# Conditioned bidirectional gated linear-attention mixer followed by a gated convolutional FFN

A Trainium2 kernel in Tile, and a series of changes to it. Each change is traced through the code, then its result is given.

`mixer_scan` walks two groups, eight heads and three units of three 128-token tiles. Each `unit` runs matmuls on high and low float32r halves on the tensor engine, sigmoids and copies on ScalarE, and elementwise work on VectorE, and returns `part_t`, `part_s`, `part_k` and `part_o`, which the `section` of the following units executes. The per-tile results go to the DRAM tiles `stash`, while the generator `rest` computes the remaining conditioning rows into `m_rows`. `mixer_out` then walks the tiles downward from `NT - 2` to 0 with the backward state `Sb`, and the FFN follows. Tracked reads and writes of tiles, together with the release of pool slots, order the engines and DMAs.

## The inputs

The reference program's inputs, by name, type and shape:

~~~text
x: float32 [1, 2048, 1024]
c: float32 [1, 1024]
ctx: float32 [1, 256, 1024]
c_ctx: float32 [1024]
w_ada: float32 [1, 1024, 6144]
b_ada: float32 [1, 6144]
norm_g: float32 [1, 2, 1024]
hg_w_in: float32 [1, 1024, 5120]
hg_lb_logits: float32 [2, 2, 1024]
hg_gnorm: float32 [1, 128]
hg_w_out: float32 [1, 1024, 1024]
lru_w_in: float32 [0, 1024, 2048]
lru_conv_w: float32 [0, 4, 1024]
lru_conv_b: float32 [0, 1024]
lru_wa: float32 [0, 2, 4, 256, 256]
lru_ba: float32 [0, 2, 1024]
lru_wx: float32 [0, 2, 4, 256, 256]
lru_bx: float32 [0, 2, 1024]
lru_lambda: float32 [0, 2, 1024]
lru_w_out: float32 [0, 1024, 1024]
ffn_w_up: float32 [1, 1024, 5632]
ffn_conv_w: float32 [1, 3, 5632]
ffn_conv_b: float32 [1, 5632]
ffn_w_down: float32 [1, 2816, 1024]
final_g: float32 [1024]
~~~

## The kernel

This version passes the check below. Parts that the changes do not touch are left out, as marked.

~~~python
import numpy as np
from contextlib import ExitStack
import concourse.bass as bass
import concourse.tile as tile
import concourse.bacc as bacc
from concourse import mybir
from concourse.bass_utils import run_bass_kernel_spmd
F32 = mybir.dt.float32
F32R = mybir.dt.float32r
BF16 = mybir.dt.bfloat16
U32 = mybir.dt.uint32
AF = mybir.ActivationFunctionType
OP = mybir.AluOpType
AX = mybir.AxisListType
PSUM = bass.MemoryType.PSUM
DRAM = bass.MemoryType.DRAM
D = 1024
T = 2048
TC = 256
NH = 8
KT = 8
NT = T // 128
FF = 2816
NFF = FF // 128
EPS = 1e-6
HALF = T // 2
HT = NT // 2
HJ = HT // 2
V_C, V_CC, V_NG, V_LB, V_GN, V_BA, V_N = 0, 8, 16, 32, 64, 65, 113
V_CW, V_CB = 0, 132
V_CN = 176
GROUPS = (
# ... lines 33 to 35 left out
UN = 384
NSC = 3
NS = 12
SEG = 33
BY_DOT = (2, 4, 6, 7)
ORDER = """
# ... lines 42 to 48 left out
def body(ctx, tc, a, out):
    nc = tc.nc
    pe, act, dve, pool, sp = nc.tensor, nc.scalar, nc.vector, nc.gpsimd, nc.sync
    cst = ctx.enter_context(tc.tile_pool(name="cst", bufs=1))
    dr = ctx.enter_context(tc.tile_pool(name="dr", bufs=1, space=DRAM))
    m_rows = [dr.tile([1, D], F32, name=f"m_row{i}") for i in range(4)]
    stash = [dr.tile([128, 2, NH, 2, 128], F32, name=f"stash{i}") for i in range(NT)]
    lat_d = [dr.tile([128, D], F32, name=f"lat{i}") for i in range(NT)]
    vec = cst.tile([128, V_N], F32, name="vec")
    sp.dma_start(vec, a["vecs"])
    ident = cst.tile([128, 128], F32, name="ident")
# ... lines 60 to 62 left out
    def small(name, shape=(128, 8), dt=F32):
        return cst.tile(list(shape), dt, name=name)
    mhalf = small("mhalf", (128, 16))
    pool.memset(mhalf, -0.5)
    def rms_scale(dst, ss, n, width):
        dve.tensor_scalar(dst, ss, 1.0 / width, EPS, OP.mult, OP.add)
        pool.tensor_tensor(dst, dst, mhalf[:, 0:n], OP.pow)
    def split(h, l, src):
        act.activation(h, src, AF.Copy)
        dve.tensor_tensor(l, src, h.bitcast(F32), OP.subtract)
# ... lines 73 to 79 left out
    def pool_(stack, name, bufs=1, **kw):
        return stack.enter_context(tc.tile_pool(name=name, bufs=bufs, reuse_waits="tile", **kw))
    def is_late(h, t):
        return h == NH - 1 and t == NT - 1
    def transpose4(xt, g, psp, tag, bufs):
        tp = psp.tile([128, 4, 128], F32, name="tp", tag=tag, bufs=bufs)
        for j in range(4):
            k = g * 4 + j
            pe.transpose(tp[:, j, :], xt[:, k * 128:(k + 1) * 128], ident)
        return tp
    def transpose_mod(xt, hm, g, psp, A, B, tag, bufs, on_act):
        modulate(transpose4(xt, g, psp, tag, bufs), hm, g, A, B, on_act)
# ... lines 92 to 103 left out
    Sf = hp.tile([128, NH, 128], F32, name="Sf")
    Sb = hp.tile([128, NH, 128], F32, name="Sb")
# ... lines 106 to 111 left out
    PLACE = {("h", 0): 0, ("l", 0): 1, ("h", 1): 2, ("l", 1): 3, ("l", 2): 4, ("h", 2): 5}
    parts = {}
    def place(i, shape, dt, name):
        return (hq if i == 5 else hp).tile(shape, dt, name=name, tag=f"place{i}", bufs=1)
    def part(v, u):
        if (v, u) not in parts:
            parts[v, u] = place(PLACE[v, u], [128, KT, UN], F32R, f"h{v}{u}")
        return parts[v, u]
    def g_tiles(p):
        return [p.tile([128, KT, 128], F32R, name=n, tag=n, bufs=1) for n in ("gh", "gl")]
    class Hidden:
        def __init__(self, u, unit, xp, ps, x=None):
            self.u, self.unit, self.xp, self.ps, self.x = u, unit, xp, ps, x
            self.sq = []
            self.nc = 128 * sum(t < 0 for t in GROUPS[unit // 3][unit % 3])
        def load(self):
            if self.x is None:
                self.x = self.xp.tile([128, KT, UN], F32, name="xT", tag="xT")
            sp.dma_start(self.x, a["xt"][self.unit])
# ... lines 131 to 136 left out
        def sums(self, i):
            q = self.sq[0]
            for i, j, n in (((0, 2, 2),), ((4, 6, 2),), ((0, 4, 2), (0, 1, 1)))[i]:
                dve.tensor_tensor(q[:, i:i + n], q[:, i:i + n], q[:, j:j + n], OP.add)
        def scales(self):
            self.total()
            self.root()
            self.spread0()
        def total(self):
            self.zs = z = self.ps.tile([128, NSC, 2], F32, name="zs", tag="tr")
# ... lines 147 to 149 left out
        def root(self):
            rs = self.xp.tile([128, NSC], F32, name="rsx", tag="rsx", bufs=2)
            rms_scale(rs, self.zs[:, :, 0], NSC, D)
            self.rs = rs
        def spread0(self):
            self.dg = self.xp.tile([128, NSC, 128], F32, name="dg", tag="dg")
            diag(self.dg, self.rs)
        def spread(self):
            z = self.ps.tile([128, 1, UN], F32, name="zr", tag="tr")
            pe.matmul(z[:, 0], ones, self.dg.rearrange("p s n -> p (s n)"), start=True, stop=True)
            self.z = z
        def scaled(self, g):
            x = self.x[:, g * 4:g * 4 + 4]
            dve.tensor_tensor(x, x, self.z.to_broadcast([128, 4, UN]), OP.mult)
# ... lines 164 to 169 left out
        def high(self, ks):
            act.activation(part("h", self.u)[:, ks], self.x[:, ks], AF.Copy)
        def low(self, ks):
            dve.tensor_tensor(part("l", self.u)[:, ks], self.x[:, ks],
                              part("h", self.u)[:, ks].bitcast(F32), OP.subtract)
        def pairs(self):
# ... lines 176 to 180 left out
            return [lambda k=k: pair(k) for k in range(0, KT, 2)]
        def steps(self):
            return [lambda: (self.load(), self.squares(0), self.squares(1)),
                    lambda: [self.sums(i) for i in range(3)], self.scales,
                    lambda: (self.spread(), self.scaled(0), self.scaled(1))] + self.pairs()
    def diag(dst, w):
        n = w.shape[-1]
        dve.tensor_tensor(dst, ident.rearrange("p (o n) -> p o n", o=1).to_broadcast([128, n, 128]),
                          w[..., None].to_broadcast([128, n, 128]), OP.mult)
    def load_w(h, ty, wh, wl):
        raw = rawp.tile([128, D], F32, name="raw", tag="raw")
        sp.dma_start(raw, a["w_in"][h, ty])
        split(wh, wl, raw.rearrange("p (k n) -> p k n", k=KT))
    def head_tiles():
        feat = [tuple(wp.tile([128, KT, 128], F32R, name=n, tag=n) for n in ("wh", "wl"))
                for _ in range(2)]
        return feat, *[wp.tile([128, KT, 384], F32R, name=n, tag=n, bufs=1) for n in ("vh", "vl")]
    def type_parts(w, ty):
        if 1 <= ty <= 2:
            return w[0][ty - 1]
        i = 2 if ty == 0 else ty - 3
        return [v[:, :, i * 128:(i + 1) * 128] for v in w[1:]]
    def load_head(h):
        w = head_tiles()
        for ty in (1, 2, 0, 3, 4):
            load_w(h, ty, *type_parts(w, ty))
        return w
    def begin(xp, ps):
# ... lines 209 to 217 left out
        def piece(j):
            for i in range(2):
                blocks[j, i] = t = p0.tile([128, D], F32, name="wada", tag="wada", bufs=12)
                sp.dma_start(t, a["ada"][j, i])
        def raw_w(*types):
            for ty in types:
                raws[ty] = p0.tile([128, D], F32, name="wada", tag="wada", bufs=12)
                sp.dma_start(raws[ty], a["w_in"][0, ty])
        def high_w(ty):
            raws[ty] = raws[ty].rearrange("p (k n) -> p k n", k=KT)
            act.activation(type_parts(w, ty)[0], raws[ty], AF.Copy)
        def low_w(ty):
            wh, wl = type_parts(w, ty)
            dve.tensor_tensor(wl, raws[ty], wh.bitcast(F32), OP.subtract)
# ... lines 232 to 244 left out
        mx = p0.tile([128, 16], F32, name="mx")
        e2 = p0.tile([128, 2, 16], F32, name="e2")
        eb = p0.tile([128, 32], F32, name="eb")
        pool.memset(eb, float(np.e))
        bp = p0.tile([128, 8], F32, name="bp")
        acc = p0.tile([128, 2, 8], F32, name="dot")
        dgs = place(2, [128, 16, 128], F32, "dgs")
        silrow = xp.tile([128, 2, D], F32, name="silrow", tag="xT")
        spread = [ps.tile([128, 512], F32, name="z", tag=t, bufs=n)
# ... lines 254 to 256 left out
        def diag_s(q):
            qs = slice(q * 4, q * 4 + 4)
            diag(dgs[:, qs], sil[:, qs])
        def spread_s(q):
            qs = slice(q * 4, q * 4 + 4)
            pe.matmul(spread[q], ones, dgs[:, qs].rearrange("p s n -> p (s n)"),
                      start=True, stop=True)
        def copy_s(q):
            act.activation(silrow[:, q // 2, q % 2 * 512:(q % 2 + 1) * 512], spread[q], AF.Copy)
# ... lines 266 to 276 left out
        def by_pe(j, i):
            z = ps.tile([128, 2, 64], F32, name="z", tag="sc", bufs=3)
# ... lines 279 to 283 left out
        def dot(j, m):
            junk = xp.tile([128, D], F32, name="junk", tag="acc")
            dve.scalar_tensor_tensor(junk, blocks[j, 1], 1.0, silrow[:, m], OP.mult, OP.mult,
                                     accum_out=acc[:, m, j:j + 1])
        z2 = {}
        def ada(j, i):
            z2[j, i] = by_pe(j, i)
        def shift(j):
            act.activation(B1[:, :, j], z2.pop((j, 0)), AF.Identity,
                           bias=vec[:, V_BA + j:V_BA + j + 1])
        def scale(j):
            act.activation(A1[:, :, j], acc[:, :, j] if j in BY_DOT else z2.pop((j, 1)),
                           AF.Identity, bias=bp[:, j:j + 1], scale=ng[:, j:j + 1])
        zs = []
        first = [n for n in ORDER if n in [f"g{k}" for k in range(KT)]]
        def gates(k):
            if not zs:
                zs.extend(ps.tile([128, UN], F32, name="z", tag="pj", bufs=3) for _ in range(2))
# ... lines 302 to 340 left out
    def gate_row(g, i, bias_col, p=rawp):
        sp.dma_start(g, m_rows[i].to_broadcast([128, D]))
        b = p.tile([128, D], F32, name="raw", tag="raw")
        sp.dma_start(b, a["b_ada"][:, bias_col:bias_col + D].to_broadcast([128, D]))
        dve.tensor_tensor(g, g, b, OP.add)
    wos = {}
    def w_out_part(v, k):
        if (v, k) not in wos:
            if k < 6:
                keys = [(v, k // 3 * 3 + i) for i in range(3)]
                p = PLACE[v, k // 3]
            else:
                keys = [("h", 6), ("h", 7), ("l", 6)]
                p = 4
            w = place(p, [128, 3, D], F32R, "wo")
            wos.update({key: w[:, i] for i, key in enumerate(keys)})
        return wos[v, k]
    rest_of_wo = []
    def mixer_scan():
# ... lines 360 to 371 left out
        def mask(name):
            m = fix.tile([128, 4, 32], F32, name=name)
            pool.memset(m, 1.0)
            return m
        def causal(m, back):
            s = -1 if back else 1
            pool.affine_select(out=m, in_=m, pattern=[[32 * s, 4], [s, 32]],
                               compare_op=OP.is_ge, fill=0.0, base=0, channel_multiplier=-s)
        def by_two(m):
            return m.rearrange("p (a c) b -> p c a b", c=2)
# ... lines 382 to 397 left out
        d1 = fix.tile([128, NS, SEG], BF16, name="d1")
        pool.memset(d1, 0.0)
        pool.memset(d1[:, :, 0:1], 1.0)
        Fs = [fix.tile([128, 2, NS, SEG], F32, name=f"F{i}") for i in range(2)]
        ABs = [[fix.tile([128, 128], F32, name=f"AB{i}{d}") for d in range(2)] for i in range(NSC)]
        TBs = [fix.tile([128, 4, NSC, 4], F32, name=f"TB{i}") for i in range(2)]
        TXs = [fix.tile([128, NSC, 4], F32, name=f"TX{i}") for i in range(2)]
# ... lines 405 to 410 left out
        count = {"F": 0}
        def mm3(o, sh, sl, mh, ml):
            for k in range(KT):
                pe.matmul(o, sh[:, k], mh[:, k], start=k == 0, stop=False)
                pe.matmul(o, sh[:, k], ml[:, k], start=False, stop=False)
                pe.matmul(o, sl[:, k], mh[:, k], start=False, stop=k == KT - 1)
        def unit(h, w, u, tiles, section, todo, begun=None, pace=6, keep=True):
# ... lines 418 to 425 left out
            F = Fs[slot]
            n_todo = len(todo)
            def fill(m=1):
                done[0] += m
                while todo and (n_todo - len(todo)) * pace < done[0] * n_todo:
                    todo.pop(0)()
            done = [0]
            for d in range(2):
                if begun:
                    z = begun[d]
                else:
                    z = ps.tile([128, UN], F32, name="z", tag="pj", bufs=3)
                    mm3(z, *feat[d], vh, vl)
                zv = z.rearrange("p (c t) -> p c t", t=32)
                act.activation(F[:, d, :, 1:SEG], zv if d else zv[:, :, 31::-1], AF.Sigmoid)
                j = d * NH + h
                dve.tensor_scalar(F[:, d, :, 1:SEG], F[:, d, :, 1:SEG],
                                  oml[:, j:j + 1], lb[:, j:j + 1], OP.mult, OP.add)
                if d:
                    for f in section:
                        f()
                fill(1 + d)
            v = gp.tile([128, NSC, 128], F32, name="v", tag="v", bufs=2)
            sts, qts = {}, {}
            def values(s, n):
                z = ps.tile([128, n], F32, name="z", tag="pj", bufs=3)
                c = slice(s * 128, (s + 1) * 128)
                mm3(z, vh[:, :, c], vl[:, :, c], wvh[:, :, 0:n], wvl[:, :, 0:n])
                if n > 256:
                    qt = gp.tile([128, 128], F32, name="qt", tag="qt", bufs=1)
                    act.activation(qt, z[:, 256:], AF.Copy)
                    qts[s] = qt
                act.activation(v[:, s], z[:, 0:128], AF.Copy)
                st = late
                if not is_late(h, tiles[s]):
                    st = gp.tile([128, 3, 128], F32, name="st", tag="st", bufs=6)
                act.activation(st[:, 1], z[:, 128:256], AF.Sigmoid)
                dve.tensor_tensor(st[:, 1], z[:, 128:256], st[:, 1], OP.mult)
                sts[s] = st
            def ctx_values():
                z = ps.tile([128, s0, 128], F32, name="z", tag="pj", bufs=3)
                mm3(z, wvh[:, :, 0:128], wvl[:, :, 0:128], vh[:, :, 0:s0 * 128],
                    vl[:, :, 0:s0 * 128])
                vt = gp.tile([128, s0, 128], F32, name="vt", tag="kt", bufs=3)
                act.activation(vt, z, AF.Copy)
                return vt
            q = gp.tile([128, nq], F32, name="q", tag="q", bufs=2)
            if s0:
                qz = ps.tile([128, nq], F32, name="qz", tag="tr")
                for s in range(s0, NSC):
                    values(s, 384)
                    fill(1)
                vt = ctx_values()
                for s in range(s0, NSC):
                    pe.transpose(qz[:, (s - s0) * 128:(s - s0 + 1) * 128], qts[s], ident)
                fill(1)
            else:
                qz = ps.tile([128, nq], F32, name="z", tag="pj", bufs=3)
                mm3(qz, wvh[:, :, 256:384], wvl[:, :, 256:384], vh, vl)
            act.activation(q, qz, AF.Sigmoid)
            dve.tensor_tensor(q, qz, q, OP.mult)
            if not s0:
                fill(2)
            S = gp.tile([128, 2, NS, SEG], F32, name="S", tag="S")
# ... lines 490 to 493 left out
            ke = gp.tile([128, 2, NS, 32], F32, name="ke", tag="ke", bufs=2)
# ... lines 495 to 501 left out
            rt = gp.tile([128, 2, NS], F32, name="rt", tag="rt", bufs=2)
            dve.reciprocal(rt[:, :, lat], S[:, :, lat, 32])
            qp = gp.tile([128, 3, NS, 32], F32, name="qp", tag="qp", bufs=2)
# ... lines 505 to 508 left out
            TB, TX = TBs[slot], TXs[slot]
            sd = gp.tile([128, 2, NSC], F32, name="sd", tag="sd", bufs=2)
# ... lines 511 to 523 left out
            def scaled(dst, src, w):
                w = w[..., None].to_broadcast(list(w.shape) + [32])
                dve.tensor_tensor(dst, src, w, OP.mult)
            def seg(x):
                return x.rearrange("p (s g) t -> p s g t", g=4)[:, s0:]
            TBf = TB.rearrange("p r s g -> p r (s g)")
            kd = gp.tile([128, 2, NS, 32], F32, name="kd", tag="kd")
            scaled(kd, ke, TBf[:, 1:3])
            qi = gp.tile([128, 2, NS, 32], F32, name="qi", tag="qi", bufs=2)
            scaled(qi[:, :, lat], qp[:, 0:2, lat], TBf[:, 0:4:3, lat])
            far = seg(qp[:, 2])
            scaled(far[:, :, 0::2], seg(qp[:, 1])[:, :, 0:2], TX[:, s0:, 0::2])
            scaled(far[:, :, 1::2], seg(qp[:, 0])[:, :, 2:4], TX[:, s0:, 1::2])
            def walk(x, *ap):
                return bass.AP(tensor=x.tensor, offset=x.offset, ap=[list(x.ap[0]), *ap])
            def every_other(x, n, odd):
                return walk(x[:, 0, g0 + odd], [(NS + 1 - 2 * odd) * n, 2],
                             [2 * n, (NS - g0) // 2], [1, n])
            kx = gp.tile([128, NS, 32], F32, name="kx", tag="kx", bufs=2)
            act.activation(kx[:, g0:].rearrange("p (a c) t -> p c a t", c=2),
                           every_other(ke, 32, 0), AF.Copy)
            for x, odd in ((ke, 1), (qp, 0)):
                w = every_other(rt[..., None], 1, odd).to_broadcast([128, 2, (NS - g0) // 2, 32])
                x = every_other(x, 32, odd)
                dve.tensor_tensor(x, x, w, OP.mult)
            if not s0:
                for s in range(NSC):
                    values(s, 256)
                    fill(1)
            fill(len(todo))
            kts, ats, before = [], {}, {}
            def ways(s):
                return [d for d in range(2) if tiles[s] != (NT - 1, 0)[d]]
            def part_t():
                if s0:
                    z = ps.tile([128, s0, 128], F32, name="z", tag="pj", bufs=3)
                    for s in range(s0):
                        pe.transpose(z[:, s], vt[:, s], ident)
                    act.activation(v[:, 0:s0], z, AF.Copy)
                two = ps.tile([128, 2, 2, 128], F32, name="tr", tag="tr")
                one = ps.tile([128, 2, 128], F32, name="tr", tag="kv")
                for s, tr in enumerate((two[:, 0], two[:, 1], one)):
                    for d in ways(s):
                        pe.transpose(tr[:, d], kd[:, d, 4 * s:4 * s + 4], ident)
                    kt = gp.tile([128, 2, 128], F32, name="kt", tag="kt", bufs=3)
                    ds = slice(ways(s)[0], ways(s)[-1] + 1)
                    act.activation(kt[:, ds], tr[:, ds], AF.Copy)
                    kts.append(kt)
                for s in range(s0, NSC):
                    qb = qi[:, 1, 4 * s:4 * s + 4].rearrange("p g t -> p (g t)")
                    if is_late(h, tiles[s]):
                        pool.tensor_copy(late[:, 3], qb)
                    else:
                        sp.dma_start(stash[tiles[s]][:, 0, h, 1], qb)
            def part_s(s, sc):
                g4 = slice(4 * s, 4 * s + 4)
# ... lines 580 to 584 left out
                at = gp.tile([128, 128], F32, name="at", tag="at", bufs=3)
# ... lines 586 to 593 left out
            def part_k():
                two = ps.tile([128, 2, 2, 128], F32, name="kv", tag="tr")
                one = ps.tile([128, 2, 128], F32, name="kv", tag="kv")
# ... lines 597 to 600 left out
                if s0:
                    kb = gp.tile([128, s0, 128], F32, name="kb", tag="st", bufs=6)
# ... lines 603 to 606 left out
                for s, (t, kv) in enumerate(zip(tiles, kvs)):
                    if s >= s0 and t:
                        act.activation(sts[s][:, 2], kv[:, 1], AF.Copy)
                        if not is_late(h, t):
                            q_ = act if h == NH - 1 and t > NT - 4 else sp
                            q_.dma_start(stash[t][:, 0, h, 0], sts[s][:, 2])
                    before[s] = forward.get(h)
                    if t == NT - 1:
                        continue
                    S_ = Sf[:, h]
                    if s < NSC - 1 or keep:
                        S_ = gp.tile([128, 128], F32, name="Sx", tag="Sx", bufs=4)
                    if before[s] is None:
                        dve.tensor_copy(S_, kv[:, 0])
                    else:
# ... lines 622 to 624 left out
            def part_o(s, o):
                pe.matmul(o, qi[:, 0, 4 * s:4 * s + 4], before[s], start=True, stop=False)
                pe.matmul(o, ats[s], v[:, s], start=False, stop=True)
                t, st = tiles[s], sts[s]
                act.activation(st[:, 0], o, AF.Copy)
                if not is_late(h, t):
                    q_ = act if h == NH - 1 and t > NT - 4 else sp
                    q_.dma_start(stash[t][:, 1, h], st[:, 0:2])
            lats = range(s0, NSC)
            return part_t, [(s, part_s) for s in lats], part_k, [(s, part_o) for s in lats]
        def section(outs, turn=None, scores=(), values=None, banks=None):
            banks = {} if banks is None else banks
            def bank(s):
                if s not in banks:
                    banks[s] = ps.tile([128, 4, 128], F32, name="sc", tag="sc", bufs=3)
                return banks[s]
            steps = [lambda s=s, f=f: f(s, bank(s)[:, 3]) for s, f in outs]
            if turn:
                steps.append(turn)
                steps += [lambda s=s, f=f: f(s, bank(s)) for s, f in scores]
                steps.append(values)
            return steps
        def ada_rest():
            for i in range(4):
                acc = xp.tile([128, D], F32, name="acc", tag="acc")
                c = i * D
                for k in range(KT):
                    raw = rawp.tile([128, D], F32, name="raw", tag="raw")
                    sp.dma_start(raw, a["w_ada"][k * 128:(k + 1) * 128, c:c + D])
                    if k == 0:
                        dve.tensor_scalar(acc, raw, sil[:, k:k + 1], None, OP.mult)
                    else:
                        dve.scalar_tensor_tensor(acc, raw, sil[:, k:k + 1], acc, OP.mult, OP.add)
                    if k < KT - 1:
                        yield
                row = rawp.tile([1, D], F32, name="row", tag="raw")
                for n in range(2):
                    z = ps.tile([1, 512], F32, name="z", tag="pj", bufs=3)
                    pe.matmul(z, ones[:, 0:1], acc[:, n * 512:(n + 1) * 512], start=True, stop=True)
                    act.activation(row[:, n * 512:(n + 1) * 512], z, AF.Copy)
                sp.dma_start(m_rows[i], row)
                yield
        def gate1():
            g1 = xp.tile([128, D], F32, name="g1", tag="xT")
            gate_row(g1, 0, 2 * D)
            g1s.append(g1)
        def out_weight(k):
            raw = rawp.tile([128, D], F32, name="raw", tag="raw")
            sp.dma_start(raw, a["w_out"][k * 128:(k + 1) * 128, :])
            dve.scalar_tensor_tensor(raw, raw, vec[:, V_GN:V_GN + 1], g1s[0], OP.mult, OP.mult)
            if k < KT - 2:
                split(w_out_part("h", k), w_out_part("l", k), raw)
            else:
                rest_of_wo.append(raw)
        def last_tile():
            t, ko, rows = NT - 1, {}, gp.tile([128, 2, NS], F32, name="rt", tag="rt", bufs=2)
            parts_ = ((0, slice(0, 4)), (1, slice(4, NH - 1)))
            ois, n = {}, lambda hs: slice(0, hs.stop - hs.start)
            ss, rs = rows[:, 0, 0:NH - 1], rows[:, 1, 0:NH - 1]
            def load():
                for p, hs in parts_:
                    for i, tag in enumerate(("wh", "wl")):
                        ko[i, p] = wp.tile([128, 4, 2, 128], F32, name="ko", tag=tag)
                        sp.dma_start(ko[i, p][:, n(hs)], stash[t][:, i, hs])
            def inter():
                for p, hs in parts_:
                    oi = ois[p] = ps.tile([128, 4, 128], F32, name="oi", tag="pj", bufs=3)
                    for h in range(hs.start, hs.stop):
                        pe.matmul(oi[:, h % 4], ko[0, p][:, h % 4, 1], Sb[:, h], start=True, stop=True)
                    o = ko[1, p][:, n(hs), 0]
                    dve.tensor_tensor(o, o, oi[:, n(hs)], OP.add)
                    act.activation(oi[:, n(hs)], o, AF.Square)
            def norms():
                for p, hs in parts_:
                    dve.tensor_reduce(ss[:, hs], ois[p][:, n(hs)], AX.X, OP.add)
                rms_scale(rs, ss, NH - 1, 128)
            def gated(p, hs):
                for h in range(hs.start, hs.stop):
                    o = ko[1, p][:, h % 4]
                    dve.scalar_tensor_tensor(o[:, 0], o[:, 0], rs[:, h:h + 1], o[:, 1],
                                             OP.mult, OP.mult)
            def states(p, hs):
                for h in range(hs.start, hs.stop):
                    dve.scalar_tensor_tensor(Sb[:, h], Sb[:, h], decb[:, h, t:t + 1],
                                             ko[0, p][:, h % 4, 0], OP.mult, OP.add)
            def turn(p, hs):
                tp = ps.tile([128, 4, 128], F32, name="tp", tag="pj", bufs=3)
                for h in range(hs.start, hs.stop):
                    pe.transpose(tp[:, h % 4], ko[1, p][:, h % 4, 0], ident)
                split(gh0[:, hs], gl0[:, hs], tp[:, n(hs)])
            return ([load, inter, norms] + [lambda a=a, f=f: f(*a) for f in (gated, turn, states)
                                            for a in parts_])
        g1s = []
        rest = ada_rest()
        todo, outs, last_outs, waiting, forward = [], (), (), (), {}
        steps = 0
        for g, units in enumerate(GROUPS):
            for h in range(NH):
# ... lines 723 to 726 left out
                for u, tiles in enumerate(units):
                    pace = 8 if (g, h) == (0, NH - 1) and u or (g, h, u) == (1, 0, 0) else 6
                    now = section(outs, *waiting)
                    if steps:
                        now.append(lambda: next(rest, None))
                    parts_now = unit(h, w, u, tiles, now, todo, begun, pace,
                                     u < len(units) - 1)
                    todo, begun = [], None
                    outs = last_outs
                    *waiting, last_outs = parts_now
                    if g == 1 and h == NH - 1 and u == 1:
                        more = last_tile()
                        todo += more[:3]
                    steps = h > 0 or u == 2
                    if g == h == u == 0:
                        todo += hid[2].steps()
                    if g == 0 and h == NH - 1:
                        todo += Hidden(u, 3 + u, xp, ps).steps()
                    if g == 1 and h == NH - 1:
                        if u == 0:
                            todo.append(gate1)
                        for j, k in enumerate(range(3 * u, min(3 * u + 3, KT))):
                            todo.insert(len(todo) if u < 2 else j,
                                        lambda k=k: out_weight(k))
        banks = {}
        now = section(outs, *waiting, banks=banks)
        for f in (more[3:5] + todo + now[:4] + more[5:7] + now[7:] + now[4:7]
                  + section(last_outs, banks=banks) + more[7:]):
            f()
        split(w_out_part("h", KT - 2), w_out_part("l", KT - 2), rest_of_wo[0])
        act.activation(w_out_part("h", KT - 1), rest_of_wo[1], AF.Copy)
    gh0, gl0 = g_tiles(hp)
    mixer_scan()
# ... lines 760 to 762 left out
    def mrow_T(i):
        return m_rows[i].rearrange("o (k p) -> p (o k)", p=128)
# ... lines 765 to 769 left out
    RIGHT = ("B11", "T2", "T1", "T3", "B21", "B22", "T4")
    EARLY = ("B11", "B21", "B22")
    LEFT = {"B11": "A11", "T2": "S2", "T1": "S1", "T3": "S3", "B21": "A12", "B22": "S4", "T4": "A22"}
    RH = [128, HJ, 2, 4, 128]
    rhs_d = [{n: dr.tile(RH, F32, name=f"rhs{h}{n}") for n in RIGHT} for h in range(2)]
    NC = NFF // 2
    m_d = [[dr.tile([128, NC, HT, 128], F32, name=f"m{i}{k}") for k in range(2)] for i in range(2)]
    t_d = [[dr.tile([128, 512], F32, name=f"t{i}{c}") for c in range(NC)] for i in range(2)]
    h2s = ctx.enter_context(ExitStack())
    h2p = pool_(h2s, "h2p", side="right")
    rhs = {n: h2p.tile(RH, F32R, name=f"r{n}", tag=f"r{n}", bufs=1) for n in EARLY}
    conv = h2p.tile([128, V_CN + 96], F32, name="conv")
    UW = HALF + 4
    def u_tile(p, which):
        return p.tile([128, UW], F32, name=f"u{which}", tag=f"u{which}", bufs=2)
    def cols(u, odd):
        return u[:, 1:1 + HALF].rearrange("p (j o n) -> p j o n", o=2, n=128)[:, :, odd]
# ... lines 787 to 792 left out
    def split_w(p, src, tag, bufs):
        w = p.tile([128, 2, 4, 128], F32R, name="w", tag=tag, bufs=bufs)
        split(w[:, 0], w[:, 1], src)
        return w
    class Pair:
        def __init__(self, half, c):
            self.half, self.c, self.w = half, c, {}
        def load(self, p):
            self.raw = []
            for b in (self.c, NFF + self.c):
                r = p.tile([128, 2, 4, 128], F32, name="raw", tag="raw", bufs=4)
                sp.dma_start(r.rearrange("p i k n -> p (i k n)"), a["w_up"][b])
                self.raw.append(r)
        def sums(self, p, e):
            self.sums_to(e, *[p.tile([128, 4, 128], F32, name=n, tag=n, bufs=2)
                              for n in ("s1", "s2")])
        def sums_in(self, raw, s):
            self.raw = raw
            self.sums_to(dve, s[:, 0], s[:, 1])
# ... lines 812 to 817 left out
        def fourth(self, e):
            s2 = self.src["S2"]
            e.tensor_tensor(s2, self.src["A12"], s2, OP.subtract)
            self.src["S4"] = s2
        def split(self, n):
            if n == "S4" and n not in self.src:
                self.fourth(pool)
            self.w[n] = split_w(wp, self.src[n], "w", RING)
    begun = []
    first_pairs = [Pair(1, q) for q in range(2)]
    fa, fr, fp = [ctx.enter_context(ExitStack()) for _ in range(3)]
    def mixer_out(c3):
# ... lines 830 to 835 left out
        wo7 = wk.tile([128, D], F32R, name="wo7", tag="wo7", bufs=1)
        wos["l", KT - 1] = wo7
        def load_stash(i, t):
            ko = wk2.tile([128, NH, 2, 128], F32, name=("kq", "og")[i], tag=("kq", "og")[i])
            for hs in ((slice(0, NH),) if t < NT - 3 else (slice(0, NH - 1), slice(NH - 1, NH))):
                r = 0 if t or i else 1
                sp.dma_start(ko[:, hs, r:], stash[t][:, i, hs, r:])
            return ko
        kqs, gts = {}, {}
        def heads(t, between=()):
            if t:
                kqs[t - 1] = load_stash(0, t - 1)
            kq, og = kqs.pop(t), gts.pop(t)
            between = list(between)
            ss = wk.tile([128, NH], F32, name="ss8", tag="ss8")
            rs = wk.tile([128, NH], F32, name="rs8", tag="rs8")
            q4s = [slice(q4 * 4, (q4 + 1) * 4) for q4 in range(2)]
            ois = []
            for hs in q4s:
                oi = ps.tile([128, 4, 128], F32, name="oi", tag="oi")
                for j in range(4):
                    h = hs.start + j
                    pe.matmul(oi[:, j], kq[:, h, 1], Sb[:, h], start=True, stop=True)
                ois.append(oi)
            for hs, oi in zip(q4s, ois):
                o = og[:, hs, 0]
                dve.tensor_tensor(o, o, oi, OP.add)
                if between:
                    between.pop(0)()
                act.activation(oi, o, AF.Square)
            for h in range(NH if t else 0):
                dve.scalar_tensor_tensor(Sb[:, h], Sb[:, h], decb[:, h, t:t + 1],
                                         kq[:, h, 0], OP.mult, OP.add)
            for hs, oi in zip(q4s, ois):
                dve.tensor_reduce(ss[:, hs], oi, AX.X, OP.add)
            if between:
                between.pop(0)()
            rms_scale(rs, ss, NH, 128)
            for h in range(NH):
                dve.scalar_tensor_tensor(og[:, h, 0], og[:, h, 0], rs[:, h:h + 1],
                                         og[:, h, 1], OP.mult, OP.mult)
            return og
        def heads_T(og):
            turns.append(0)
            gh, gl = g_tiles(wk if len(turns) % 2 else hp)
            for q4 in range(2):
                hs = slice(q4 * 4, (q4 + 1) * 4)
                tp = ps.tile([128, 4, 128], F32, name="tp", tag="tr", bufs=4)
                for j in range(4):
                    pe.transpose(tp[:, j], og[:, q4 * 4 + j, 0], ident)
                split(gh[:, hs], gl[:, hs], tp)
            return gh, gl
        def residual(n, lat, gh, gl, between=()):
            cs = slice(n * 512, (n + 1) * 512)
            y = ps.tile([128, 512], F32, name="y", tag="y")
            for k in range(KT):
                if between and k >= KT - len(between):
                    between[k - KT]()
                pe.matmul(y, gh[:, k], wos["h", k][:, cs], start=k == 0, stop=False)
# ... lines 895 to 897 left out
        def norm_steps(lat, xn):
            ss = wn.tile([128, 1], F32, name="ss", tag="ss")
            rs = wn.tile([128, 1], F32, name="rs", tag="rs")
# ... lines 901 to 917 left out
        def turned(xn, between=lambda: None):
            hm = wn.tile([128, KT, 128], F32, name="hm", tag="hm", bufs=3)
# ... lines 920 to 924 left out
        def norm2(t, hm):
            a, b = hm[:, 0:4], hm[:, 4:8]
            if t % 2:
                t3 = wn.tile([128, 4, 128], F32, name="t3", tag="t3", bufs=1)
# ... lines 929 to 947 left out
        lat = wn.tile([128, D], F32, name="lat", tag="lat")
        sp.dma_start(lat, a["x"][(NT - 1) * 128:NT * 128])
        with tc.manual_schedule(engines={pe.engine}):
            oi = ps.tile([128, 128], F32, name="oi", tag="oi")
            pe.matmul(oi, late[:, 3], Sb[:, h7], start=True, stop=True)
            o = late[:, 0]
            ss, rs = [wk.tile([128, NH], F32, name=n, tag=n)[:, 0:1] for n in ("ss8", "rs8")]
# ... lines 955 to 962 left out
            def turn7():
                tp = ps.tile([128, 128], F32, name="tp", tag="tr", bufs=4)
                pe.transpose(tp, o, ident)
                split(gh0[:, h7], gl0[:, h7], tp)
# ... lines 967 to 976 left out
        for t in range(NT - 2, -1, -1):
            lat = wn.tile([128, D], F32, name="lat", tag="lat")
            sp.dma_start(lat, a["x"][t * 128:(t + 1) * 128])
            if t:
                xn = wn.tile([128, D], F32, name="xn", tag="xn", bufs=1)
# ... lines 982 to 991 left out
            if t == 1:
                c5.close()
                rp2 = pool_(fr, "rp2", side="right")
                scratch = rp2.tile(RH, F32, name="er", tag="rT4", bufs=1)
                rhs["T2"] = rp2.tile(RH, F32R, name="rT2", tag="rT2", bufs=1)
# ... lines 997 to 1015 left out
            elif t:
                nxt = []
                def begin_last():
                    nxt.append(wn.tile([128, D], F32, name="xn", tag="xn", bufs=1))
                    for f in norm_steps(lat, nxt[0]):
                        f()
# ... lines 1022 to 1031 left out
        rhs["T1"] = rp1.tile(RH, F32R, name="rT1", tag="rT1", bufs=1)
# ... lines 1033 to 1038 left out
        xn = wn.tile([128, D], F32, name="xn", tag="xn", bufs=1)
        with tc.manual_schedule(engines={pe.engine}):
# ... lines 1041 to 1047 left out
            for q in range(2):
                z = ps.tile([128, HJ, 128], F32, name="z", tag="y")
                acc_mm(z, w4[q][0], rhs["B11"], True)
                u2 = h2p.tile([128, HJ, 128], F32, name="u2", tag="u2", bufs=2)
# ... lines 1052 to 1060 left out
            for q in range(2):
                z = ps.tile([128, HJ, 128], F32, name="z", tag="oi")
# ... lines 1063 to 1071 left out
    RING = NFF // 2
    LOOK = RING - 2
    bnd = wk.tile([128, 2 * NFF, 2], F32, name="bnd", bufs=1)
    def load_rhs(half, n):
        rhs[n] = homes.get(n, h2p).tile(RH, F32R, name=f"r{n}", tag=f"r{n}", bufs=1)
        sp.dma_start(rhs[n].bitcast(F32), rhs_d[half][n])
    class Middle:
# ... lines 1079 to 1091 left out
        def tap(self, i, k):
# ... lines 1093 to 1095 left out
            if k == 1:
                self.edges(i)
                self.r[i] = wk.tile([128, UW], F32, name="r", tag=f"r{i}")
# ... lines 1099 to 1135 left out
    def b_block(i, j, c, raw):
        r = (i * NC + c) * 128
        sp.dma_start(raw, a["w_down"][r:r + 128, j * 512:(j + 1) * 512])
        return raw
    def a_block(i, k, c, raw):
        sp.dma_start(raw, m_d[i][k][:, c].rearrange("p j n -> p (j n)"))
        return raw
    def right_split(s, src):
        w = wp.tile([128, 2, 512], F32R, name="wd", tag="w", bufs=RING)
        split(w[:, 0], w[:, 1], src)
        rights[s] = w[:, 0], w[:, 1]
    first_raw = []
    def down_begin(i):
        if i == 2:
            for k in range(2):
                r = wk.tile([128, 2, 512], F32, name="rawd", tag="raw", bufs=4)
                first_raw.extend(b_block(0, 0, 2 * k + n, r[:, n]) for n in range(2))
        if i == 6:
            for c in range(2):
                r = wk.tile([128, HALF], F32, name="m0", tag="raw", bufs=4)
# ... lines 1156 to 1158 left out
        if i == 12:
            ms = h2p.tile([128, 2, 2, HALF], F32R, name="ms", tag="rB21", bufs=1)
# ... lines 1161 to 1185 left out
    def up_step(g):
# ... lines 1187 to 1190 left out
        if n == "B11":
            z = bank["a", q] = ps.tile([128, HJ, 128], F32, name="za", tag="za")
            acc_mm(z, w, r, True)
            u2s[q] = h2p.tile([128, HJ, 128], F32, name="u2", tag="u2", bufs=2)
            act.activation(u2s[q], z, AF.Copy)
        elif n == "T2":
            z = ps.tile([128, HJ, 128], F32, name="zb", tag="zb")
            acc_mm(z, w, r, True)
            dve.tensor_tensor(u2s[q], u2s[q], z, OP.add)
        elif n == "T1":
            z = bank["d", q] = ps.tile([128, HJ, 128], F32, name="zd", tag="zd")
# ... lines 1202 to 1204 left out
        elif n == "T3":
            z = bank["c", q] = ps.tile([128, HJ, 128], F32, name="zc", tag="zc")
# ... lines 1207 to 1250 left out
    gt = h2p.tile([128, 3, D], F32, name="gt", tag="rB11", bufs=1)
# ... lines 1252 to 1256 left out
    sums = mk.tile([128, 2, NT], F32, name="sums")
    ST = [128, HT, 512]
    P = h2p.tile(ST, F32, name="P", tag="rB22", bufs=1)
    X = mk.tile(ST, F32, name="X")
    st = {}
    def left_raw():
        return wk.tile([128, HALF], F32, name="lr", tag="lr", bufs=4)
    def load_left(s):
        ph, c = divmod(s, NC)
        if ph == 0:
            if c < 6:
                return [a_block(0, 0, c, wk.tile([128, HALF], F32, name="m0", tag="raw", bufs=4))]
# ... lines 1269 to 1277 left out
    def left_split(s, width, src, **kw):
        h = mk.tile([128, HALF], F32R, name="mh", tag="mh", bufs=3)
        l = mk.tile([128, HALF], F32R, name="ml", tag="ml", bufs=3)
# ... lines 1281 to 1293 left out
    def load_right(s):
# ... lines 1295 to 1301 left out
        for i, blk in enumerate(blocks):
            if i == len(blocks) - 1:
                r = h2p.tile([128, 512], F32, name="u2", tag="u2", bufs=2)
            else:
                r = wk.tile([128, 512], F32, name="rr", tag="rr", bufs=2)
# ... lines 1307 to 1326 left out
    def gate2(dh, v):
        dve.tensor_tensor(v, v, g2[:, dh * 512:(dh + 1) * 512], OP.mult)
    def residual2(t, dh, v):
        cs = slice(dh * 512, (dh + 1) * 512)
        lat = wk.tile([128, 512], F32, name="latd", tag="latd", bufs=3)
# ... lines 1332 to 1334 left out
    def square(t, dh, v):
        sq = wk.tile([128, 512], F32, name="sq", tag="sq", bufs=1)
        act.activation(sq, v, AF.Square, accum_out=sums[:, dh, t:t + 1])
    def finish(t, vs):
        ss = wk.tile([128, 1], F32, name="ssf", tag="ssf", bufs=2)
        rs = wk.tile([128, 1], F32, name="rsf", tag="rsf", bufs=2)
# ... lines 1341 to 1370 left out
                def c11(j=j):
                    residual2(2 * j, 0, P[:, j])
                    square(2 * j, 0, P[:, j])
# ... lines 1374 to 1376 left out
                def c21(j=j):
                    square(2 * j + 1, 0, X[:, j])
                    finish(2 * j + 1, (X[:, j], st["c22", j]))
# ... lines 1380 to 1383 left out
    N = 6 * NC
# ... lines 1385 to 1393 left out
    S = V = None
    for s in range(N):
        ph, c = divmod(s, NC)
        if s == 4:
# ... lines 1398 to 1401 left out
            S = wk.tile([128, NC, HT, 128], F32, name="S")
        if s == 4 * NC // 2:
            V = h2p.tile(ST, F32, name="V", tag="rB21", bufs=1)
# ... lines 1405 to 1408 left out
        if c == 0 and ph in (0, 4, 5):
            ys = [ps.tile([128, 512], F32, name="y", tag="y") for _ in range(HT)]
# ... lines 1411 to 1424 left out
    def prepare_last(i):
        if i < len(pieces):
            j, cs = pieces[i]
            left_split(N + i, len(cs) * 128, S[:, cs.start:cs.stop, j], n=128)
    for i in range(2):
        prepare_last(i)
    for i, (j, cs) in enumerate(pieces):
        prepare_last(i + 2)
        if cs.start == 0:
            z = ps.tile([128, 512], F32, name="y", tag="y")
# ... lines 1435 to 1463 left out
def kernel(**inputs):
    arrs = layout(**inputs)
    nc = bacc.Bacc("TRN2", target_bir_lowering=False, num_devices=1, dynamic_dma_scratch_size=2048)
    aps = {n: nc.dram_tensor(f"in_{n}_dram", v.shape, F32, kind="ExternalInput").ap()
           for n, v in arrs.items()}
    out = nc.dram_tensor("out_0_dram", (T, D), F32, kind="ExternalOutput").ap()
# ... lines 1470 to 1475 left out
~~~

## The check

Each version is built for the chip and then run in the instruction-level simulator with its race detector on. The run must end, and the outputs must be finite and agree with the reference within bounds. A version can fail by a data race (a PSUM bank conflict among them), a semaphore race, a deadlock, NaN or inf, wrong values, a read of memory that it has not written, or a refusal by the build. The simulator fills memory that was never written with NaN and refuses most reads of bytes that still belong to an earlier tile. Tile gives a tile its slot at its first write; tiles of one tag take their slots in the order in which the code first writes them, while other ready work may be reordered; a deadlock over slots is found when the kernel is built.

## Change 1, to the kernel above

~~~diff
--- before.py
+++ after.py
@@ -632,8 +632,8 @@
                     q_.dma_start(stash[t][:, 1, h], st[:, 0:2])
             lats = range(s0, NSC)
             return part_t, [(s, part_s) for s in lats], part_k, [(s, part_o) for s in lats]
-        def section(outs, turn=None, scores=(), values=None, banks=None):
-            banks = {} if banks is None else banks
+        def section(outs, turn=None, scores=(), values=None):
+            banks = {}
             def bank(s):
                 if s not in banks:
                     banks[s] = ps.tile([128, 4, 128], F32, name="sc", tag="sc", bufs=3)
@@ -726,10 +726,7 @@
                     w = load_head(h)
                 for u, tiles in enumerate(units):
                     pace = 8 if (g, h) == (0, NH - 1) and u or (g, h, u) == (1, 0, 0) else 6
-                    now = section(outs, *waiting)
-                    if steps:
-                        now.append(lambda: next(rest, None))
-                    parts_now = unit(h, w, u, tiles, now, todo, begun, pace,
+                    parts_now = unit(h, w, u, tiles, section(outs, *waiting), todo, begun, pace,
                                      u < len(units) - 1)
                     todo, begun = [], None
                     outs = last_outs
@@ -737,7 +734,9 @@
                     if g == 1 and h == NH - 1 and u == 1:
                         more = last_tile()
                         todo += more[:3]
-                    steps = h > 0 or u == 2
+                    if h > 0 and steps < 16 * (g + 1):
+                        next(rest, None)
+                        steps += 1
                     if g == h == u == 0:
                         todo += hid[2].steps()
                     if g == 0 and h == NH - 1:
@@ -748,10 +747,9 @@
                         for j, k in enumerate(range(3 * u, min(3 * u + 3, KT))):
                             todo.insert(len(todo) if u < 2 else j,
                                         lambda k=k: out_weight(k))
-        banks = {}
-        now = section(outs, *waiting, banks=banks)
-        for f in (more[3:5] + todo + now[:4] + more[5:7] + now[7:] + now[4:7]
-                  + section(last_outs, banks=banks) + more[7:]):
+        now = section(outs, *waiting)
+        for f in (more[3:5] + todo + now[:4] + more[5:7] + now[4:] + section(last_outs)
+                  + more[7:]):
             f()
         split(w_out_part("h", KT - 2), w_out_part("l", KT - 2), rest_of_wo[0])
         act.activation(w_out_part("h", KT - 1), rest_of_wo[1], AF.Copy)
~~~

The change steps the `rest` generator directly after each `unit` call, counted against `16 * (g + 1)`, rather than inside the section, and ends the mixer with `section(last_outs)` on its own `banks`, with scores and `part_k` run consecutively. Two things are to be checked: whether the counted steps write every `m_rows` entry before its first reader, and whether the closing sections' `sc` tiles all obtain slots with `bufs=3`.

`ada_rest` yields after `k` = 0 to 6 and again after `sp.dma_start(m_rows[i], row)`, which is 8 resumes per row and 32 for four rows. With `h > 0`, seven heads of three units give 21 calls per group, and the bound stops them at 16, then at 32. Row 0 is stored by the 8th resume (`g` 0, `h` 3, `u` 1) and the last row by the 32nd (`g` 1, `h` 6, `u` 0). `gate1`, which reads row 0, is queued at `g` 1, `h` 7, and `mrow_T` is defined after `mixer_scan()`. Each store precedes its reader in the code, so the tracked dependency makes the reader wait for the store's completion.

An `sc` tile is 4 * 128 * 4 = 2048 bytes per partition, one bank. In `now`, `outs` and `scores` share one tile per `s`, at most three. `section(last_outs)` makes up to three more, and each first write waits for a tile whose users all stand in `now[:4]` and `now[4:]`, ahead of it. None of those users needs the last `part_o`, so every slot is granted.

Verdict: it passes the check.

Result: the version passed the check.

## Change 2, to the kernel above

~~~diff
--- before.py
+++ after.py
@@ -462,21 +462,12 @@
                 act.activation(st[:, 1], z[:, 128:256], AF.Sigmoid)
                 dve.tensor_tensor(st[:, 1], z[:, 128:256], st[:, 1], OP.mult)
                 sts[s] = st
-            def ctx_values():
-                z = ps.tile([128, s0, 128], F32, name="z", tag="pj", bufs=3)
-                mm3(z, wvh[:, :, 0:128], wvl[:, :, 0:128], vh[:, :, 0:s0 * 128],
-                    vl[:, :, 0:s0 * 128])
-                vt = gp.tile([128, s0, 128], F32, name="vt", tag="kt", bufs=3)
-                act.activation(vt, z, AF.Copy)
-                return vt
             q = gp.tile([128, nq], F32, name="q", tag="q", bufs=2)
             if s0:
                 qz = ps.tile([128, nq], F32, name="qz", tag="tr")
                 for s in range(s0, NSC):
                     values(s, 384)
                     fill(1)
-                vt = ctx_values()
-                for s in range(s0, NSC):
                     pe.transpose(qz[:, (s - s0) * 128:(s - s0 + 1) * 128], qts[s], ident)
                 fill(1)
             else:
@@ -546,7 +537,17 @@
                 w = every_other(rt[..., None], 1, odd).to_broadcast([128, 2, (NS - g0) // 2, 32])
                 x = every_other(x, 32, odd)
                 dve.tensor_tensor(x, x, w, OP.mult)
-            if not s0:
+            if s0:
+                z = ps.tile([128, s0, 128], F32, name="z", tag="pj", bufs=3)
+                mm3(z, wvh[:, :, 0:128], wvl[:, :, 0:128], vh[:, :, 0:s0 * 128],
+                    vl[:, :, 0:s0 * 128])
+                vt = gp.tile([128, s0, 128], F32, name="vt", tag="kt", bufs=3)
+                act.activation(vt, z, AF.Copy)
+                z = ps.tile([128, s0, 128], F32, name="z", tag="pj", bufs=3)
+                for s in range(s0):
+                    pe.transpose(z[:, s], vt[:, s], ident)
+                act.activation(v[:, 0:s0], z, AF.Copy)
+            else:
                 for s in range(NSC):
                     values(s, 256)
                     fill(1)
~~~

The change drops `ctx_values`, transposes each `qts[s]` inside the `values` loop, and computes `vt` and its transpose into `v[:, 0:s0]` after the `qp` scaling, with `part_t` left as printed. Two things are to be checked: whether `wvh`, `wvl`, `vh` and `vl` still hold this unit's operands at the later `mm3`, and whether `vt` keeps its `kt` slot until `part_t` has read it.

`w = load_head(h)` stands outside the loop over `u`, so the head's tiles of tags `vh` and `vl` (`wvh` and `wvl` in `unit`), made with `bufs=1`, are replaced only after all units of that head have used them. The hidden parts are rewritten by `high` and `low`, and `Hidden(u, 3 + u, xp, ps).steps()` is queued after unit `u` returns, so it runs inside a unit with another `u`. `out_weight`, which takes over the `place` slots of unit `u`, is likewise queued after that unit returns. The `else` branch runs `values(s, 256)` on the same four names at this very point. The later `mm3` therefore reads this unit's operands.

The `kt` tag has 3 slots. The previous unit's three `kt` tiles are finished in the section run in the `d` loop; the matmuls of `part_o`, which come later, read `qi`, `before`, `ats` and `v` only. `vt` then takes one slot, and no `kt` tile is made before this unit's `part_t`. There the transposes of `vt` precede the first new `kt`, so two new tiles take the free slots and the third gets its slot once those transposes are done. `part_t` writes the same values into `v[:, 0:s0]` a second time.

Verdict: it passes the check.

Result: the version passed the check.

## Change 3, on top of change 1

~~~diff
--- before.py
+++ after.py
@@ -747,9 +747,8 @@
                         for j, k in enumerate(range(3 * u, min(3 * u + 3, KT))):
                             todo.insert(len(todo) if u < 2 else j,
                                         lambda k=k: out_weight(k))
-        now = section(outs, *waiting)
-        for f in (more[3:5] + todo + now[:4] + more[5:7] + now[4:] + section(last_outs)
-                  + more[7:]):
+        k = len(todo) - 6
+        for f in more[3:5] + todo[:k + 2] + more[5:7] + todo[k + 2:] + more[7:]:
             f()
         split(w_out_part("h", KT - 2), w_out_part("l", KT - 2), rest_of_wo[0])
         act.activation(w_out_part("h", KT - 1), rest_of_wo[1], AF.Copy)
@@ -836,8 +835,7 @@
         def load_stash(i, t):
             ko = wk2.tile([128, NH, 2, 128], F32, name=("kq", "og")[i], tag=("kq", "og")[i])
             for hs in ((slice(0, NH),) if t < NT - 3 else (slice(0, NH - 1), slice(NH - 1, NH))):
-                r = 0 if t or i else 1
-                sp.dma_start(ko[:, hs, r:], stash[t][:, i, hs, r:])
+                sp.dma_start(ko[:, hs], stash[t][:, i, hs])
             return ko
         kqs, gts = {}, {}
         def heads(t, between=()):
@@ -861,7 +859,7 @@
                 if between:
                     between.pop(0)()
                 act.activation(oi, o, AF.Square)
-            for h in range(NH if t else 0):
+            for h in range(NH):
                 dve.scalar_tensor_tensor(Sb[:, h], Sb[:, h], decb[:, h, t:t + 1],
                                          kq[:, h, 0], OP.mult, OP.add)
             for hs, oi in zip(q4s, ois):
~~~

The change replaces the closing `section` calls with slices of `todo` and `more`, makes `load_stash` load both planes for every tile, and updates `Sb` at every `t`. Two things are to be checked: whether every `part_t`, `part_s`, `part_k` and `part_o` pending after the last `unit` still runs, and whether `stash[0][:, 0, :, 0]` is written before `load_stash` reads it.

After the last `unit`, `todo` is emptied and receives `out_weight(6)` and `out_weight(7)`. With length 2, `k` is -4, so `todo[:k + 2]` is empty and `todo[k + 2:]` holds both. The loop runs these and the steps of `more`; no `section` is built, so `waiting`, `outs` and `last_outs` are never executed.

Six units of `NSC` = 3 hold 2 context and 16 latent tiles, and the forward state passes through them upward, so the last unit is tiles 13 to 15, those of `t > NT - 4`. Head 7's stores into `stash[14]` are in its `part_t`, `part_k` and `part_o`. `load_stash` for tile 14 gives `slice(NH - 1, NH)` its own DMA, and all it reads is NaN.

`stash[0][:, 0, :, 0]` is a second fault, since `part_k` stores under `if s >= s0 and t`, but tile 0's `kq` is loaded later, by `heads(1)`. `late[:, 3]` loses its write too.

Verdict: it produces NaN or inf.

Result: the version produced NaN or inf.

~~~text
NonfiniteError: stash14_78 has 32768 nan elements, 100%
~~~

## Change 4, on top of change 1

~~~diff
--- before.py
+++ after.py
@@ -861,7 +861,7 @@
                 if between:
                     between.pop(0)()
                 act.activation(oi, o, AF.Square)
-            for h in range(NH if t else 0):
+            for h in range(NH):
                 dve.scalar_tensor_tensor(Sb[:, h], Sb[:, h], decb[:, h, t:t + 1],
                                          kq[:, h, 0], OP.mult, OP.add)
             for hs, oi in zip(q4s, ois):
~~~

The change makes `heads` run the `Sb` update, with `decb` and `kq[:, h, 0]`, for all `NH` heads at every `t`, including `t == 0`. Two things are to be checked: whether `kq[:, h, 0]` has been written in the tile that `load_stash` returns for `t == 0`, and whether `decb[:, h, 0:1]` holds written values for every head.

For `t` = 0 and `i` = 0, `r = 0 if t or i else 1` gives 1. As 0 is below `NT - 3`, one DMA fills `ko[:, hs, 1:]` for all 8 heads. Of the 2 * 128 * 4 = 1024 bytes per head and partition, plane 1's 512 are written and plane 0's 512 are not. The tiles for `t` = 14 down to 0 are 15 tiles of tag `kq` passing through the pool's slots, so plane 0 still holds bytes of an earlier `kq`. The loop now runs 8 times at `t` = 0, and its first `dve.scalar_tensor_tensor` takes `kq[:, h, 0]` as an input: a read of bytes that belong to another tile.

`decb[:, h, t:t + 1]` is the scalar of that same instruction. Whatever column 0 holds, the `kq` operand of head 0 already makes the read illegal.

No printed line would compute a different result: the matmuls on `Sb[:, h]` for tile 0 precede the update, and tile 0 ends the backward walk. The simulator's ownership rule is broken all the same.

Verdict: it reads memory that it has not written, or goes out of bounds.

Result: the version read memory that it had not written, or went out of bounds.

~~~text
RuntimeError: Attempt to read data for sbuf tensor kq_16216 (id: 1547) accessed memory that's potentially conflicting with
  - kq_15909 (line 837, 
~~~

## Change 5, on top of change 1

~~~diff
--- before.py
+++ after.py
@@ -836,8 +836,7 @@
         def load_stash(i, t):
             ko = wk2.tile([128, NH, 2, 128], F32, name=("kq", "og")[i], tag=("kq", "og")[i])
             for hs in ((slice(0, NH),) if t < NT - 3 else (slice(0, NH - 1), slice(NH - 1, NH))):
-                r = 0 if t or i else 1
-                sp.dma_start(ko[:, hs, r:], stash[t][:, i, hs, r:])
+                sp.dma_start(ko[:, hs], stash[t][:, i, hs])
             return ko
         kqs, gts = {}, {}
         def heads(t, between=()):
~~~

The change removes the offset `r` from `load_stash`, so that each DMA moves both planes of `stash[t][:, i, hs]` for every `t` and `i`. Two things are to be checked: whether every element of `stash[0][:, 0]` has been written before the DMA reads it, and whether `heads` keeps the contents of `kq[:, :, 0]` out of every result at `t == 0`.

`part_k` is where the backward key-value product reaches plane 0: `q_.dma_start(stash[t][:, 0, h, 0], sts[s][:, 2])`, under `if s >= s0 and t:`. At `t` = 0 the condition is false for all 8 heads, so that store is never issued. `part_t` stores only `stash[tiles[s]][:, 0, h, 1]`, which is plane 1. `heads(1)` then calls `load_stash(0, 0)`; as 0 is below `NT - 3`, `hs` is `slice(0, NH)`, and the single DMA now reads `stash[0][:, 0, hs]` with both planes. Plane 0 of every head, 128 columns on each of 128 partitions, is DRAM that nothing has filled, so the DMA's source contains NaN.

In `heads`, tile 0 uses `kq[:, h, 1]` in the matmuls, and `for h in range(NH if t else 0)` runs no trip, so `kq[:, h, 0]` enters neither `Sb` nor `og`. The second place holds, and a chip would merely copy unused bytes. The check still fails, because the transfer itself reads memory that was never written.

Verdict: it produces NaN or inf.

Result: the version produced NaN or inf.

~~~text
NonfiniteError: stash0_64 has 131072 nan elements, 50%
~~~
